# A change to a kernel

A Trainium2 kernel in raw Bass. Each change is traced through the code before it is run; then its result is given, and at the end why.

## The inputs

From the reference program:

~~~python
D_MODEL = 1024
BATCH = 1
SEQ = 1024
DEPTH = 1
HEAD = 64
RMS_EPS = 1e-6
A_WIDTH = D_MODEL
A_HEADS = A_WIDTH // HEAD
DECAY_LORA = 64
ICL_LORA = 64
GATE_LORA = 128
VRES_LORA = 32
A_COLS = 3 * A_WIDTH + DECAY_LORA + ICL_LORA + GATE_LORA
A_SPLITS = (A_WIDTH, 2 * A_WIDTH, 3 * A_WIDTH, 3 * A_WIDTH + DECAY_LORA, 3 * A_WIDTH + DECAY_LORA + ICL_LORA)
GN_EPS = 64e-5
DILATION_GROUPS = ((128, 1), (512, 4), (2048, 16))
B_HEADS_PER_GROUP = 4
B_HEADS = B_HEADS_PER_GROUP * len(DILATION_GROUPS)
B_WIDTH = B_HEADS * HEAD
B_OUT = B_HEADS_PER_GROUP * HEAD
B_COLS = 3 * B_WIDTH
DIL_BLOCK = 128
ROPE_THETA = 10000.0
C_WIDTH = D_MODEL
C_GROUPS = 8
C_CHUNK = 128
C_COLS = 2 * C_WIDTH
LN_EPS = 1e-5
N_BRANCHES = 3
GATE_COLS = N_BRANCHES * D_MODEL
IN_COLS = A_COLS + B_COLS + C_COLS + GATE_COLS
IN_SPLITS = (A_COLS, A_COLS + B_COLS, A_COLS + B_COLS + C_COLS)
N_GROUPS = 4
EXPERTS_PER_GROUP = 8
N_EXPERTS = N_GROUPS * EXPERTS_PER_GROUP
TOP_K = 2
~~~

The reference program's inputs, by name, type and shape:

~~~text
x: float32 [1, 1024, 1024]
norm_mix: float32 [1, 1024]
w_in: float32 [1, 1024, 10752]
mu_a: float32 [1, 3328]
w_decay0: float32 [1, 1024]
w_decay2: float32 [1, 64, 1024]
a0: float32 [1, 1024]
a2: float32 [1, 64, 1024]
g2: float32 [1, 128, 1024]
k_k: float32 [1, 1024]
k_a: float32 [1, 1024]
r_k: float32 [1, 16, 64]
lnx_w: float32 [1, 1024]
lnx_b: float32 [1, 1024]
vres_mu: float32 [0, 32]
vres_w1: float32 [0, 1024, 32]
vres_w2: float32 [0, 32, 1024]
vres_b: float32 [0, 1024]
sgu_ln_w: float32 [1, 1024]
sgu_ln_b: float32 [1, 1024]
sgu_ws: float32 [1, 8, 128, 128]
sgu_bs: float32 [1, 8, 128]
gate_b: float32 [1, 3, 1024]
w_pa: float32 [1, 1024, 1024]
w_pb: float32 [1, 256, 1024]
w_pc: float32 [1, 1024, 1024]
w_out: float32 [1, 1024, 1024]
norm_ffn: float32 [1, 1024]
router_grp: float32 [1, 1024, 4]
router_grp_b: float32 [1, 4]
router_exp: float32 [1, 1024, 32]
router_exp_b: float32 [1, 32]
moe_w1: float32 [1, 32, 1024, 512]
moe_w3: float32 [1, 32, 1024, 512]
moe_w2: float32 [1, 32, 512, 1024]
norm_final: float32 [1024]
~~~

## The kernel

This version passes the check below. Parts that the changes do not touch are left out, as marked.

~~~python
from contextlib import ExitStack
import concourse.bass as bass
from concourse import mybir
import numpy as np
F32 = mybir.dt.float32
I32 = mybir.dt.int32
U32 = mybir.dt.uint32
U8 = mybir.dt.uint8
ALU = mybir.AluOpType
ACT = mybir.ActivationFunctionType
AX = mybir.AxisListType
ds = bass.ds
P = 128
T = 1024
D = 1024
KT = D // P
NT = T // P
HALF = 512
HEAD = 64
A_WIDTH = D
PAIRS = A_WIDTH // P
# ... lines 22 to 33 left out
WIDE_UNITS = (*range(LEAD_UNITS), LAST_WINDOW, SIDE_UNITS - 1)
# ... lines 35 to 38 left out
A_COLS = 3 * A_WIDTH + 256
# ... lines 40 to 43 left out
C_WIDTH = D
IN_COLS = A_COLS + B_COLS + 2 * C_WIDTH + 3 * D
COL_B = A_COLS
# ... lines 47 to 52 left out
N_GROUPS = 4
PER_GROUP = 8
N_EXPERTS = N_GROUPS * PER_GROUP
FF = D // 2
SLOTS = P
HALF_SLOTS = SLOTS // 2
STATIC_EXPERTS = (0, 2, 1)
STATIC_HALVES = 2
STATIC = len(STATIC_EXPERTS)
TOP = STATIC
WHOLE = 13
SMALL = N_EXPERTS - WHOLE
UNITS = WHOLE - STATIC_HALVES // 2 + (SMALL + 1) // 2
# ... lines 66 to 68 left out
RING = 10
# ... lines 70 to 75 left out
def unit_order():
# ... lines 77 to 84 left out
    first = [(tuple(range(STATIC_HALVES)), 0)] + [((r,), r - shared) for r in range(STATIC_HALVES, STATIC)]
# ... lines 86 to 91 left out
ROWS = {}
# ... lines 93 to 97 left out
N_ROWS = _n
# ... lines 99 to 146 left out
class Steps:
    def __init__(self, sem, names, lead):
        self.sem, self.names, self.lead, self.seen = sem, names, lead, 0
    def start(self, engine):
        engine.sem_inc(self.sem, self.lead * len(self.names))
# ... lines 152 to 155 left out
    def after(self, name, i=0):
        return (i + self.lead) * len(self.names) + self.names.index(name) + 1
class Kit:
    def __init__(self, nc, tag, ctx, cleared_later=None):
        self.nc, self.tag, self.ctx, self.cleared_later = nc, tag, ctx, cleared_later
    def sb(self, name, shape, dt=F32):
        return self.ctx.enter_context(self.nc.sbuf_tensor(f"{self.tag}_{name}", shape, dt))
    def ps(self, name, shape, dt=F32):
        return self.ctx.enter_context(self.nc.psum_tensor(f"{self.tag}_{name}", shape, dt))
    def sem(self, name):
        if self.cleared_later is not None:
            self.cleared_later.append(self.nc.alloc_semaphore(f"{self.tag}_{name}"))
            return self.cleared_later[-1]
        return self.ctx.enter_context(self.nc.semaphore(f"{self.tag}_{name}"))
    def steps(self, name, names, lead=1):
        return Steps(self.sem(name), names, lead)
def weight_columns(w, col, n):
    return w[:, ds(col, n)].rearrange("(k p) n -> p k n", p=P)
def norm_block(nc, k, x, table_rows, ident_d, hT, table, ident, xt, diag, junk, stat, warm, blank, rows, pp, next_loads, next_clears, next_products):
# ... lines 175 to 182 left out
    mean, rstd, scaled, moved = (k.sem(f"norm_{n}") for n in ("mean", "rstd", "scaled", "hT"))
    turned = k.sem("norm_turned")
    prow = pp[:, 4, 0:N_ROWS]
    def bank2(b):
        return pp[:, b:b + 2, :].rearrange("p a n -> p (a n)")
    with nc.Block() as block:
# ... lines 189 to 198 left out
        def _(act):
            act.dma_start(rows, table_rows).then_inc(rows_in, 16)
            act.dma_start(ident[:, :], ident_d).then_inc(ident_in, 16)
# ... lines 202 to 220 left out
        def _(dve):
# ... lines 222 to 226 left out
            def scale(t):
                dve.wait_ge(squares, t + 1)
                dve.tensor_scalar(stat[:, t, 1:2], stat[:, t, 0:1], 1.0 / D, RMS_EPS, ALU.mult, ALU.add).then_inc(mean, 1)
# ... lines 230 to 236 left out
                dve.tensor_scalar(diag[t % 2], ident[:, :], stat[:, t, 2:3], None, ALU.mult).then_inc(scaled, 1)
# ... lines 238 to 240 left out
            dve.tensor_copy(table[:, :], prow).then_inc(table_ok, 1)
# ... lines 242 to 247 left out
        def _(pe):
# ... lines 249 to 253 left out
            pe.transpose(prow, rows, ident[0:N_ROWS, 0:N_ROWS]).then_inc(table_t, 1)
            for t in range(NT):
# ... lines 256 to 258 left out
                for kt in range(KT):
                    mm = pe.matmul(bank2(2 * (t % 2))[:, kt * P:(kt + 1) * P], xt[t][:, kt * P:(kt + 1) * P], diag[t % 2],
                                   start=True, stop=True)
                mm.then_inc(turned, 1)
                if t * P > HALF:
                    if t == HALF // P + 1:
# ... lines 265 to 271 stand in the diff
        J = NCH // 2
        NG = 2
        GJ = J // NG
        M = 2 * J
        GM = M // NG
        one_bd = spare_w[:, 0, :]
        below = k.sb("below", [P, CH + 1])
        strict, upto = below[:, 0:CH], below[:, 1:CH + 1]
        fold = spare_w[:, 1, 0:CH]
        lfold = k.sb("lfold", [P, 2, CH])
# ... lines 282 to 289 stand in the diff
        kx, v, icl, pw, pinv, kk, sq, Y, y_out = (
            k.sb(n, [P, T]) for n in ("k", "v", "icl", "pw", "pinv", "kk", "sq", "Y", "y_out"))
        sig, Bh, Kh, cs = pinv, kk, sq, pw
        bonus = [k.sb(f"bonus{u}", [P, T]) for u in range(2)]
# ... lines 294 to 301 left out
        Sf = k.sb("Sf", [P, 2, CH])
        gb = k.sb("gb", [P, GRID, GRID])
        tb = k.sb("tb", [P, GRID, GRID])
# ... lines 305 to 318 stand in the diff
        lora_mm = k.sem("lora_mm")
        lora_act = k.sem("lora_act")
        lora_dve = k.sem("lora_dve")
        omp_set = k.sem("omp_set")
# ... lines 323 to 344 left out
        PM = sems("pe", "w a v kk rk g var gram turn Z0 X4 T4 N4 X5 N5 UT ER LY S Y")
        PA = sems("act", "k r v sig icl sq P Pinv root yroot yq TT Z0 U LY")
        PV = sems("dve", "kadd kk cs ka kf radd rk2 vadd kmax rp kn kt pl Kh rt at b bt Bh bonus G UP step nb "
                         "Xf TN N5 diag E RH S0 Sf Y vm vc Yv Yp Yn Yl Yb Yg")
        mu = ROWS["mu_a"][0]
        first = ROWS["w_decay0"][0]
# ... lines 351 to 356 left out
        def bank2(b):
            return pp[:, b:b + 2, :].rearrange("p a n -> p (a n)")
# ... lines 359 to 424 left out
        def corner(u, tile, lower):
            if u == FREE_TILES:
                return wt[tile][:, HK * lower:HK * lower + HK, :]
            return raw_of(u)[:, HK * lower:HK * lower + HK, tile * P:(tile + 1) * P]
# ... lines 429 to 431 left out
        def raw_landed(engine, u):
            if u == FREE_TILES:
                engine.wait_ge(free_in, 32)
            else:
                engine.wait_ge(side_w_in[u == 1], 16 if u == 1 else 16 * (u + (u == 0) - (u > FREE_TILES)))
# ... lines 437 to 440 left out
        def projection(sp, j, p):
            sp.dma_start(wt[j], weight_columns(w_in, j * A_WIDTH + p * P, P)).then_inc(wt_in[j], 16)
# ... lines 443 to 446 left out
        def side_weights(sp, u):
            sp.dma_start(raw_of(u), weight_columns(w_in, side_place(u)[0], 2 * P)).then_inc(side_w_in[u == 1], 16)
        def first_loads(sp):
            sp.dma_start(side_raw[:, :, :], weight_columns(w_in, 3 * A_WIDTH, 2 * P)).then_inc(lora_w_in, 16)
# ... lines 451 to 481 left out
        def _(sp):
# ... lines 483 to 485 left out
            sp.wait_ge(pair_mm, pair_product(0, "M1"))
            sp.wait_ge(pair_sums, 4)
            projection(sp, 2, 0)
            def next_side(u):
                sp.wait_ge(side_mm, side_product({2: 0, FREE_TILES + 1: LAST_WINDOW}.get(u, u - 1), "M4") + 1)
                side_weights(sp, u)
            def free_tiles():
                sp.wait_ge(pair_mm, pair_product(PAIRS - 1, "M4"))
                sp.wait_ge(PM["v"], 2 * PAIRS)
                for tile in range(2):
                    col = side_place(FREE_TILES)[0] + tile * P
                    sp.dma_start(wt[tile], weight_columns(w_in, col, P)).then_inc(free_in, 16)
            for p in range(PAIRS):
                if p + 1 == PAIRS:
                    free_tiles()
                if p + 1 < PAIRS:
# ... lines 502 to 505 left out
                    sp.wait_ge(pair_mm, pair_product(p, "M4"))
# ... lines 507 to 517 left out
                sp.dma_start(gb[:, :, :], blocks_g[:, :, :]).then_inc(diag_in, 16)
                if p + 1 < PAIRS:
                    sp.wait_ge(pair_mm, pair_product(p + 1, "M1"))
# ... lines 521 to 523 left out
                sp.dma_start(blocks_t[:, :, :], tb[:, :, :]).then_inc(inv_out, 16)
                sp.wait_ge(PV["nb"], p + 1)
                sp.dma_start(blocks_n[:, :, :], nb[:, :, :]).then_inc(inv_out, 16)
                sp.wait_ge(inv_out, 32 * p + 32)
                sp.wait_ge(blank, 2 * p + 2)
                for src, place in ((blocks_t, inverse), (blocks_n, inverse_turned)):
# ... lines 530 to 533 left out
                if p >= 1:
                    sp.wait_ge(PM["g"], 2 * p)
                    lora(sp, 2, p)
                    sp.wait_ge(PV["Yg"], 2 * p)
                    sp.dma_start(ya_d[(p - 1) * P:p * P, :], y_out[:, :]).then_inc(y_stored, 16)
                for g in range(NG):
# ... lines 540 to 545 stand in the diff
                sp.wait_ge(side_stored[n], 16 * count * SIDE_UNITS)
            sp.wait_ge(y_stored, 16 * PAIRS)
            sp.wait_ge(w0_in, 16)
        @block.tensor
        def _(pe):
            def project(bank, w, h):
                for kt in range(KT):
                    mm = pe.matmul(pp[:, bank, :], w[:, kt, :], hT[:, kt, h * HALF:(h + 1) * HALF],
# ... lines 554 to 560 left out
            B11, B21, B22 = hT[:, 0:HK, 0:HALF], hT[:, HK:KT, 0:HALF], hT[:, HK:KT, HALF:T]
# ... lines 562 to 565 left out
            def ready(u, name):
# ... lines 567 to 603 left out
                if name == "M1" and u == LAST_WINDOW:
                    pe.wait_ge(PV["Yg"], 2 * PAIRS - 4)
# ... lines 606 to 633 left out
            def paired(p, name):
# ... lines 635 to 637 left out
                if name == "M2":
# ... lines 639 to 641 left out
                    if p >= 3:
                        pe.wait_ge(PV["Yg"], 2 * p - 4)
# ... lines 644 to 684 left out
            def project_v(p, h):
# ... lines 686 to 690 left out
                project(V_BANK[h], wt[2], h).then_inc(PM["v"], 1)
# ... lines 692 to 699 left out
            def lora_g(p, banks=(5, 6)):
# ... lines 701 to 703 left out
                elif p + 1 < PAIRS:
                    pe.wait_ge(PV["Yg"], 2 * p)
                for h in range(2):
                    across(banks[h], lw[:, 2, :], lo[:, 1, :], h).then_inc(PM["g"], 1)
            def sum_var(p, banks=(0, 1)):
# ... lines 709 to 711 left out
                if p + 1 == PAIRS:
                    pe.wait_ge(PV["Yg"], 2 * p)
                head_sums(banks, y_out).then_inc(PM["var"], 1)
# ... lines 715 to 777 left out
            def chunks(p, g):
# ... lines 779 to 811 left out
                t4.then_inc(PM["T4"], 1)
# ... lines 813 to 911 left out
            for p in range(PAIRS):
# ... lines 913 to 918 left out
                if p + 1 < PAIRS:
# ... lines 920 to 927 left out
                    paired(p + 1, "M5")
                    paired(p + 1, "M4")
                    paired(p + 1, "M3")
# ... lines 931 to 940 left out
                    chunks(p, g)
            pe.wait_ge(PV["Y"], 2 * PAIRS)
            lora_g(PAIRS - 1, (0, 3))
# ... lines 944 to 949 stand in the diff
                product, dst = {"x": ("M2", half(kx, 0)), "e1": ("M6", half(kx, 1)), "e2": ("M7", half(r_of(p), 1)),
                                "C21": ("M4", half(r_of(p), 0))}[name]
                act.wait_ge(pair_mm, pair_product(p, product))
# ... lines 953 to 956 left out
                act.activation(dst, pp[:, PAIR_BANK[product], :], ACT.Copy).then_inc(pair_copied, 1)
# ... lines 958 to 967 left out
            def shifted_k(p):
# ... lines 969 to 971 left out
                act.activation(scr[:, 1:T], kx[:, 0:T - 1], ACT.Copy, scale=column(MU_K, p)).then_inc(PA["k"], 1)
            def shifted_r(p):
# ... lines 974 to 976 left out
                act.activation(scr[:, 1:T], r_of(p)[:, 0:T - 1], ACT.Copy, scale=column(MU_R, p)).then_inc(PA["r"], 1)
# ... lines 978 to 1102 left out
            def chunks(p, g):
# ... lines 1104 to 1120 left out
                act.activation(LY[:, :, :, :, :].rearrange("p c y j n -> p (c y j n)"), bank2(2), ACT.Copy).then_inc(PA["LY"], 1)
# ... lines 1122 to 1212 left out
        def _(dve):
            dve.tensor_scalar(lom[:, :], table[:, mu + 24:mu + 26], -1.0, 1.0, ALU.mult, ALU.add).then_inc(lora_dve, 1)
            dve.tensor_scalar(omp[:, :], table[:, first:first + 8 * N_PAIR], -1.0, 1.0, ALU.mult, ALU.add).then_inc(omp_set, 1)
            B11, B12, B21, B22 = (hT[:, HK * lower:HK * lower + HK, h * HALF:(h + 1) * HALF] for lower in range(2) for h in range(2))
# ... lines 1217 to 1227 left out
            def pair_add(p, name):
                product, copy, dst = {"C11": ("M1", "x", half(kx, 0)), "C22": ("M5", "e2", half(r_of(p), 1)),
# ... lines 1230 to 1261 left out
            def side_add(u, name):
                dst, product, after = {"C11": ("x", "M2" if u in WIDE_UNITS else "M1", "x"), "F": ("e1", "M5", "e1"),
# ... lines 1264 to 1286 left out
                dve.tensor_scalar(rn[:, :], icl[:, :], column(K_A, p), rest(K_A, p), ALU.mult, ALU.add).then_inc(PV["ka"], 1)
# ... lines 1288 to 1396 left out
            def variance(p):
                dve.wait_ge(PM["var"], p + 1)
                dve.tensor_scalar(y_out[:, :], bank2(0 if p + 1 < PAIRS else 5), 1.0 / HEAD, GN_EPS, ALU.mult, ALU.add).then_inc(PV["Yv"], 1)
# ... lines 1400 to 1409 left out
            def gated(p):
                dve.wait_ge(PV["Yb"], p + 1)
                for h in range(2):
                    dve.wait_ge(PM["g"], 2 * p + h + 1)
                    dve.tensor_tensor(half(y_out, h), half(Y, h), pp[:, 5 + h if p + 1 < PAIRS else 3 * h, :], ALU.mult).then_inc(PV["Yg"], 1)
# ... lines 1415 to 1432 left out
            def chunks(p, g, other):
# ... lines 1434 to 1446 left out
                dve.wait_ge(PM["T4"], n + 1)
# ... lines 1448 to 1493 left out
                if g == 0 and p:
                    dve.wait_ge(PV["Yb"], p)
                    dve.wait_ge(PV["Yg"], 2 * p)
# ... lines 1497 to 1575 left out
            side_add(SIDE_UNITS - 1, "C22")
            side_add(SIDE_UNITS - 1, "C12")
    nc.clear_and_free_semaphores(marks)
    nc.all_engine_barrier()
# ... lines 1580 to 1586 stand in the diff
        NQK = 2 * B_WIDTH // P
        UNITS_QK = NQK // 2
        HK = KT // 2
        VB = 4
        w = k.sb("w", [P, 2, KT, P])
        wv = k.sb("wv", [P, KT, B_OUT])
        causal = k.sb("causal", [P, P])
        vb = [k.sb(f"vb{u}", [P, C_WIDTH])[:, :] for u in range(2)] + [rows[:, u, :] for u in range(2)]
        t2, cos, sin, lnw, lnb = (rows[:, i, :] for i in range(2, 7))
        tmp, wsT, bias = (rows[:, i, :].rearrange("p (g n) -> p g n", g=GROUPS) for i in range(7, 10))
# ... lines 1597 to 1603 stand in the diff
        ln_in = k.sem("ln_in")
# ... lines 1605 to 1611 stand in the diff
        values_mm = k.sem("values_mm")
        values_out = k.sem("values_out")
        zero = cos
        zero_set = k.sem("zero_set")
        zeros_out = k.sem("zeros_out")
        ws_mm = k.sem("ws_mm")
# ... lines 1618 to 1622 left out
        V = {n: k.sem(f"dve_{n}") for n in ("sin", "cos", "rot", "stats", "mean", "eps", "rstd", "norm", "w", "b", "bias", "out")}
        marks = {}
        block = ctx.enter_context(nc.Block())
# ... lines 1626 to 1632 stand in the diff
            return pp[:, b:b + 2, :].rearrange("p a n -> p (a n)")
# ... lines 1634 to 1653 stand in the diff
            def op(ins, name):
                count[0] += 1
                marks[name] = count[0]
                ins.then_inc(sums, 1)
            def after(name):
                dve.wait_ge(sums, marks[name])
            def weight_sums(q):
                a, b = 2 * q, 2 * q + 1
                s1, s2, s3, s4 = Ss[q % 2]
                weights_landed(dve, a)
                weights_landed(dve, b)
                if q >= 2:
                    dve.wait_ge(mm_done, product(q - 2, "M7"))
                op(dve.tensor_tensor(s1, corner(b, 0), corner(b, 1), ALU.add), f"S1{q}")
                op(dve.tensor_tensor(s3, corner(a, 0), corner(b, 0), ALU.subtract), f"S3{q}")
# ... lines 1669 to 1672 left out
            def rotary(n):
# ... lines 1674 to 1677 left out
                dve.tensor_tensor(QK[:, n, :], QK[:, n, :], cos[:, :], ALU.mult).then_inc(V["cos"], 1)
                dve.wait_ge(V["sin"], n + 1)
                dve.wait_ge(V["cos"], n + 1)
                dve.tensor_tensor(QK[:, n, :], QK[:, n, :], t2[:, :], ALU.add).then_inc(V["rot"], 1)
            def normalise(t):
# ... lines 1683 to 1690 left out
                if t == 0:
                    dve.wait_ge(const_in, 48)
                    dve.wait_ge(ws_mm, 1)
                    dve.tensor_tensor(wsT[:, :, :], bank2(6).rearrange("p (g n) -> p g n", g=GROUPS),
                                      causal[:, :].unsqueeze(1).to_broadcast([P, GROUPS, P]), ALU.mult).then_inc(ws_ok, 1)
# ... lines 1696 to 1699 left out
                dve.tensor_scalar(x, x, ag[u][:, 0:1], rs[u][:, 0:1], ALU.subtract,
# ... lines 1701 to 1705 left out
            def gate(t):
                if t == 0:
                    dve.wait_ge(u_act, GROUPS)
                dve.wait_ge(mixed, t + 1)
                if t >= 1:
                    dve.wait_ge(V["out"], t)
                dve.tensor_tensor(tmp[:, :, :], bank2(6).rearrange("p (g n) -> p g n", g=GROUPS), bias[:, :, :],
                                  ALU.add).then_inc(V["bias"], 1)
# ... lines 1714 to 1726 stand in the diff
                dve.wait_ge(mm_done, product(q, "M2"))
                op(dve.tensor_tensor(QK[:, a, columns(0)], m, bank(q, "M2"), ALU.add), f"C11{q}")
                if 1 <= q <= VB:
                    normalise(q - 1)
                dve.wait_ge(mm_done, product(q, "M6"))
                op(dve.tensor_tensor(QK[:, a, columns(1)], m, bank(q, "M6"), ALU.add), f"E1{q}")
# ... lines 1733 to 1736 left out
                dve.wait_ge(mm_done, product(q, "M7"))
                after(f"E1{q}")
                op(dve.tensor_tensor(QK[:, b, columns(0)], QK[:, a, columns(1)], bank(q, "M7"), ALU.add), f"E2{q}")
                op(dve.tensor_tensor(QK[:, a, columns(1)], QK[:, a, columns(1)], bank(q, "M5"), ALU.add), f"F{q}")
                after(f"E2{q}")
                op(dve.tensor_tensor(QK[:, b, columns(1)], QK[:, b, columns(0)], bank(q, "M5"), ALU.add), f"C22{q}")
                after(f"F{q}")
                op(dve.tensor_tensor(QK[:, a, columns(1)], QK[:, a, columns(1)], bank(q, "M3"), ALU.add), f"C12{q}")
                after(f"C22{q}")
                dve.wait_ge(mm_done, product(q, "M4"))
                op(dve.tensor_tensor(QK[:, b, columns(0)], QK[:, b, columns(0)], bank(q, "M4"), ALU.add), f"C21{q}")
# ... lines 1748 to 1757 left out
        def _(sp):
            def weights(n):
                sp.dma_start(tiles[n % 4], weight_columns(w_in, COL_B + n * P, P)).then_inc(w_s[n % 4], 16)
            def value_weights(dst, g):
# ... lines 1762 to 1768 stand in the diff
                sp.dma_start(dst, cd[src]).then_inc(const_in, 16)
            for t in range(VB):
                value_rows(t)
            for dst, src in ((lnw[:, :], ln_w), (lnb[:, :], ln_b), (bias[:, :, :].rearrange("p g t -> p (g t)"), bs)):
                sp.dma_start(dst, src.partition_broadcast(P)).then_inc(ln_in, 16)
            def swap(n):
                if n:
                    sp.wait_ge(V["rot"], n)
                for a in range(4):
                    b = a ^ 1
                    sp.dma_start(t2[32 * a:32 * a + 32, :], QK[32 * b:32 * b + 32, n, :]).then_inc(swapped, 16)
            for q in range(UNITS_QK):
                sp.wait_ge(sums, marks[f"C12{q}"])
                swap(2 * q)
                sp.wait_ge(mm_done, product(q, "M4"))
# ... lines 1784 to 1788 left out
                else:
                    for h in range(2):
                        sp.dma_start(yC[:, 4 * h:4 * h + 4, :], z_u[h * HALF:(h + 1) * HALF, :].rearrange("(k p) t -> p k t", p=P)).then_inc(u_in[h], 16)
                    value_weights(wv[:, :, :], 1)
                sp.wait_ge(sums, marks[f"C21{q}"])
                swap(2 * q + 1)
            sp.dma_start(w0, weight_columns(w_pc, 0, P)).then_inc(w0_in, 16)
            for t in range(VB, NT):
# ... lines 1797 to 1803 left out
                for b in range((t - VB) * share, (t - VB + 1) * share):
                    sp.dma_start(y_extra[b * SLOTS:(b + 1) * SLOTS, :], zero).then_inc(zeros_out, 16)
            sp.wait_ge(zeros_out, 16 * MAX_EXTRA)
            sp.wait_ge(w0_in, 32)
        @block.gpsimd
        def _(pool):
            pool.wait_ge(V["rot"], NQK)
            pool.memset(zero, 0.0).then_inc(zero_set, 1)
# ... lines 1812 to 1821 stand in the diff
                for c in range(HK):
                    mm = pe.matmul(bank(q, name), left[:, c, :], right[:, c, :], start=c == 0, stop=c == HK - 1)
                mm.then_inc(mm_done, 1)
            def mix(t):
# ... lines 1826 to 1830 left out
                for g in range(GROUPS):
                    mm = pe.matmul(bank2(6)[:, g * P:(g + 1) * P], vb[t % VB][:, g * P:(g + 1) * P], wsT[:, g, :],
                                   start=True, stop=True)
                mm.then_inc(mixed, 1)
            def values(n):
                g = n // 8
                name = ("M2", "M6", "M7", "M5", "M3", "M4")[n % QKV_BANKS]
                if n % 8 == 0:
                    pe.wait_ge(wv_s[g], 16)
                if n < QKV_BANKS:
                    pe.wait_ge(sums, marks[f"{QKV_LAST_READ[name]}{UNITS_QK - 1}"])
                else:
                    pe.wait_ge(values_out, n - QKV_BANKS + 1)
                src = wv[:, :, :] if g == 1 else pair_values()
                for kt in range(KT):
                    mm = pe.matmul(bank(UNITS_QK - 1, name)[:, 0:B_OUT], tile_tokens(hT[:, kt, :], n), src[:, kt, :],
                                   start=kt == 0, stop=kt == KT - 1)
                mm.then_inc(values_mm, 1)
# ... lines 1849 to 1875 stand in the diff
                    mix((n - 4) // 2)
        @block.scalar
        def _(act):
# ... lines 1879 to 1881 left out
            def gelu_channel(kt):
                act.wait_ge(u_in[kt // 4], 16)
                act.activation(yC[:, kt, :], yC[:, kt, :], ACT.Gelu).then_inc(u_act, 1)
# ... lines 1885 to 1887 left out
            for q in range(UNITS_QK):
                act.wait_ge(mm_done, product(q, "M1"))
                if q >= 2:
                    act.wait_ge(sums, marks[f"E1{q - 2}"])
                act.activation(m1[q % 2], bank(q, "M1"), ACT.Copy).then_inc(m1_s, 1)
# ... lines 1893 to 1895 left out
            for n in range(24):
                act.wait_ge(values_mm, n + 1)
                name = ("M2", "M6", "M7", "M5", "M3", "M4")[n % QKV_BANKS]
                act.activation(VS[:, n, :], bank(UNITS_QK - 1, name)[:, 0:B_OUT], ACT.Copy).then_inc(values_out, 1)
# ... lines 1900 to 1922 left out
def attention_tiles():
    tiles = []
    for group, first, count, windows, blk in SEGMENTS:
        tiles += [(group, first + i, windows, blk) for i in range(max(count, 1))]
    return tiles
def phase_attend(nc, cd, scratch, z_gate, w_pc, ya_d, QK, VS, ident, table, yA, yB, yC, mT, w_pa, w_pb, wp0, wp0_in, w0_in):
    with ExitStack() as ctx:
# ... lines 1930 to 1947 left out
        pp = k.ps("pp", [P, 8, HALF])
# ... lines 1949 to 1959 left out
        PV = k.sem("weighted")
# ... lines 1961 to 1994 left out
        def _(sp):
            sp.dma_start(mask_two[:, :], cd["mask_two"]).then_inc(const_in, 16)
            sp.dma_start(mask_pair[:, :], cd["mask_pair"]).then_inc(const_in, 16)
            def weights(kt):
                sp.dma_start(wp[kt % 2][:, :, :], weight_columns(w_pc, kt * P, P)).then_inc(wp_in[kt % 2], 16)
# ... lines 2000 to 2004 left out
            for r in range(ROUNDS):
# ... lines 2006 to 2010 left out
                if 2 <= r < 6:
                    part = slice(2 * (r - 2), 2 * (r - 1))
                    sp.dma_start(yA[:, part, :], ya_d.rearrange("(k p) t -> p k t", p=P)[:, part, :]).then_inc(ya_in, 16)
# ... lines 2014 to 2025 left out
            sp.dma_start(wp0[:, 0:KT, :], weight_columns(w_pa, 0, P)).then_inc(wp0_in, 16)
            sp.dma_start(wp0[:, KT:, :], weight_columns(w_pb, 0, P)).then_inc(wp0_in, 16)
# ... lines 2028 to 2030 left out
        def _(pe):
            def quarters():
                for n in range(2 * KT):
                    kt, h = n // 2, n % 2
                    for quarter in range(4):
                        if quarter == 0:
                            if h == 0 and kt:
                                pe.wait_ge(wp_in[kt % 2], 16 * ((kt + 1) // 2))
                            elif h == 0:
                                pe.wait_ge(w0_in, 32)
# ... lines 2041 to 2198 left out
def phase_merge(nc, z_gates, w_pa, w_pb, yA, yB, table, mT, w_out, wo, wo_in, wp0, wp0_in, spare):
    with ExitStack() as ctx:
        k = Kit(nc, "merge", ctx)
        Q = KT // 2
        HK = KT // 2
        zg = [k.sb(f"zg{u}", [P, 2, T]) for u in range(2)]
        wp = [wp0] + [k.sb(f"wp{u}", [P, KT + 2, P]) for u in range(1, 4)]
        T1, T2, T3, T4 = (spare[:, i // 2, (i % 2) * HK * HALF:(i % 2 + 1) * HK * HALF].rearrange("p (k n) -> p k n", k=HK) for i in range(4))
# ... lines 2207 to 2209 left out
        pp = k.ps("pp", [P, 8, HALF])
        w_s = [wp0_in] + [k.sem(f"w_s{u}") for u in range(1, 4)]
        g_s = [k.sem(f"g_s{u}") for u in range(2)]
        mm_done = k.sem("products")
# ... lines 2214 to 2218 left out
        marks = {}
        def product(q, name):
            return len(MERGE_ORDER) * q + MERGE_ORDER.index(name) + 1
        def bank(q, name):
            return pp[:, (product(q, name) - 1) % 8, :]
        def corner(kt, lower):
            return wp[kt % 4][:, HK * lower:HK * lower + HK, :]
        def columns(h):
            return slice(h * HALF, (h + 1) * HALF)
        B11, B12, B21, B22 = (yA[:, HK * lower:HK * lower + HK, columns(h)] for lower in range(2) for h in range(2))
# ... lines 2229 to 2231 left out
            def op(ins, name):
                count[0] += 1
                marks[name] = count[0]
                ins.then_inc(V, 1)
            def after(name):
                dve.wait_ge(V, marks[name])
# ... lines 2238 to 2269 left out
            op(dve.tensor_tensor(T1, B12, B11, ALU.subtract), "T1")
            weight_sums(0)
            after("T1")
            op(dve.tensor_tensor(T2, B22, T1, ALU.subtract), "T2")
            op(dve.tensor_tensor(T3, B22, B12, ALU.subtract), "T3")
            after("T2")
            op(dve.tensor_tensor(T4, B21, T2, ALU.subtract), "T4")
# ... lines 2277 to 2282 left out
                op(dve.tensor_tensor(e3[u], m1[u], bank(q, "M2"), ALU.add), f"C11{q}")
# ... lines 2284 to 2288 left out
                op(dve.tensor_tensor(e1[u], m1[u], bank(q, "M6"), ALU.add), f"E1{q}")
# ... lines 2290 to 2294 left out
                op(dve.tensor_tensor(e3[u], e1[u], bank(q, "M7"), ALU.add), f"E2{q}")
                after(f"E2{q}")
                op(dve.tensor_tensor(e1[u], e1[u], bank(q, "M5"), ALU.add), f"F{q}")
                op(dve.tensor_tensor(m1[u], e3[u], bank(q, "M5"), ALU.add), f"C22{q}")
                after(f"F{q}")
                op(dve.tensor_tensor(e1[u], e1[u], bank(q, "M3"), ALU.add), f"C12{q}")
# ... lines 2301 to 2308 left out
                op(dve.tensor_tensor(e3[u], e3[u], bank(q, "M4"), ALU.add), f"C21{q}")
# ... lines 2310 to 2340 left out
        def _(pe):
# ... lines 2342 to 2346 left out
            def multiply(q, name, left, right):
                out = claim(q, name)
                for c in range(HK):
                    mm = pe.matmul(out, left[:, c, :], right[:, c, :], start=c == 0, stop=c == HK - 1)
                mm.then_inc(mm_done, 1)
# ... lines 2352 to 2394 left out
def phase_out(nc, x, wr_g, wr_e, rb_g, rb_e, norm_ffn, cd, mT, wo, wo_in, free, ident, x2_d, h2_d, nf,
              slot_u, wts, unit_i, extra_i, tok_u, moe):
    with ExitStack() as ctx:
# ... lines 2398 to 2420 left out
        pp = moe["pp"]
# ... lines 2422 to 2430 left out
        first = k.sem("first")
# ... lines 2432 to 2435 left out
        marks, step = moe["marks"], moe["step"]
# ... lines 2437 to 2440 left out
        def bank2(b):
            return pp[:, b:b + 2, :].rearrange("p a n -> p (a n)")
# ... lines 2443 to 2516 left out
            link(dve.tensor_copy(tok_u[:, 0:2], pp[:, 0:2, 0:1].rearrange("p b o -> p (b o)")), "first")
# ... lines 2518 to 2632 left out
def phase_experts(nc, moe, w_d, h2_d, y_d, x2_d, x2, nf, ident, tok_u, unit_i, extra_i, slot_u, wts, norm_final, out, spare):
    with ExitStack() as ctx:
# ... lines 2635 to 2643 left out
        pp = moe["pp"]
# ... lines 2645 to 2650 left out
        ex, sums = k.sb("ex", [P, NT, N_GROUPS + 1]), k.sb("sums", [P, NT, 3])
# ... lines 2652 to 2658 left out
        C, marks, step = moe["routed"], moe["marks"], moe["step"]
        ids_set, placed, ranked, exps = (k.sem(n) for n in ("ids_set", "placed", "ranked", "exps"))
        xg, x_s, ring, w_s = moe["xg"], moe["x_s"], moe["ring"], moe["w_s"]
# ... lines 2662 to 2685 left out
        def bank2(b):
            return pp[:, b:b + 2, :].rearrange("p a n -> p (a n)")
# ... lines 2688 to 2893 left out
        def _(pool):
# ... lines 2895 to 2907 left out
            def body(i):
                pool.wait_ge(M.sem, M.after("turn", i - 1))
                pool.tensor_copy(ix[:, :], tok_u[:, ds(i + UNITS, 1)]).then_inc(Q.mark("ix"), 1)
                pool.wait_ge(Q.sem, Q.after("ix", i))
                pool.sem_inc(more_go, 1)
                pool.indirect_dma_start(xg[0][:, :], None, h2_d, bass.IndirectOffsetOnAxis(ap=ix[:, :], axis=0)).then_inc(more_x, 16)
# ... lines 2914 to 2924 left out
        def _(pe):
            def turn(n):
                pe.wait_ge(x_s[n % 2], 16 * (n // 2) + 16)
# ... lines 2928 to 2949 left out
            def lower(n):
# ... lines 2951 to 2963 left out
            def spin(n):
                pe.wait_ge(w_s[0], 16)
# ... lines 2966 to 3034 left out
        def _(act):
# ... lines 3036 to 3038 left out
            for n in range(N + 1):
# ... lines 3040 to 3044 left out
                if n:
# ... lines 3046 to 3049 left out
                    act.activation(yo[u][:, :], bank2(6), ACT.Copy).then_inc(copied, 1)
                    act.wait_ge(copied, m + 1)
                    act.dma_start(y_d[BLOCK_OF[m] * SLOTS:(BLOCK_OF[m] + 1) * SLOTS, :], yo[u][:, :]).then_inc(y_s[u], 16)
            A.start(act)
            act.sem_inc(more_y, 16)
            def body(i):
                act.wait_ge(hid_s, N)
                act.wait_ge(y_s[0], 16 * ((N + 1) // 2))
                act.wait_ge(M.sem, M.after("w1", i))
# ... lines 3059 to 3062 left out
                act.activation(yo[0][:, :], bank2(6), ACT.Copy).then_inc(A.mark("y"), 1)
                act.wait_ge(A.sem, A.after("y", i))
                act.dma_start(y_d[ds((i + UNITS) * SLOTS, SLOTS), :], yo[0][:, :]).then_inc(more_y, 16)
            each(act, body)
            for t in range(NT):
                if t in PE_TILES:
                    act.wait_ge(summed, PE_TILES.index(t) + 1)
# ... lines 3070 to 3077 left out
def program(nc, d, c, out):
    with ExitStack() as ctx:
        k = Kit(nc, "main", ctx)
        ident = k.sb("ident", [P, P])
        table = k.sb("table", [P, N_ROWS])
# ... lines 3083 to 3085 left out
        tok_u = k.sb("tok_u", [P, UNITS + MAX_EXTRA], U32)
        unit_i = k.sb("unit_i", [P, 1], I32)
        nf = k.sb("nf", [P, KT])
        with ExitStack() as mixers:
# ... lines 3090 to 3119 stand in the diff
                moe["LG"], moe["g8"], moe["e8"] = (kw.sb(name, [P, NT, n]) for name, n in (("LG", 40), ("g8", 8), ("e8", 8)))
                moe["chosen"] = kw.sb("chosen", [P, 3, NT, N_EXPERTS])
                moe["pp"], moe["routed"], moe["marks"], moe["step"] = kw.ps("pp", [P, 8, HALF]), kw.sem("routed"), {}, [0]
                moe["pos"] = moe["pp"][:, 7, 0:NT * N_EXPERTS].rearrange("p (t e) -> p t e", t=NT)
                moe["tot_col"] = moe["pp"][0:N_EXPERTS, 2, 0:N_EXPERTS]
                moe["tot"] = moe["pp"][:, 4, HALF - N_EXPERTS:HALF]
                def fetch(engine, i):
                    w, rank = expert_loads()[0][i]
                    assert rank < STATIC
                    dst = ring[i].rearrange("p (k n) -> p k n", k=KT if w != "w2" else FF // P)
                    engine.dma_start(dst, w_d[w][STATIC_EXPERTS[rank]].rearrange("(p k) n -> p k n", p=P)).then_inc(moe["w_s"][i], 16)
                moe["fetch"] = fetch
                phase_out(nc, d["x"], d["router_grp"], d["router_exp"], d["router_grp_b"], d["router_exp_b"], d["norm_ffn"], c,
                          mT, wo, wo_in, yAB, ident, d["x2"], d["h2"], nf, slot_u, wts, unit_i, extra_i, tok_u, moe)
                phase_experts(nc, moe, w_d, d["h2"], d["y"], d["x2"], mT, nf, ident, tok_u, unit_i, extra_i, slot_u, wts, d["norm_final"], out,
# ... lines 3135 to 3163 left out
~~~

## The check

Each version is built for the chip and then run in the instruction-level simulator with its race detector on. The run must end, and the outputs must be finite and agree with the reference within bounds. A version can fail by a data race, a semaphore race, a deadlock, NaN or inf, wrong values, a read of memory that it has not written, or a refusal by the build. The simulator fills memory that was never written with NaN and refuses most reads of bytes that still belong to an earlier tile.

## Change 1, to the kernel above

~~~diff
--- before.py
+++ after.py
@@ -265,7 +265,7 @@
                         pe.wait_ge(moved, HALF // P)
                         pe.wait_ge(table_ok, 1)
                     next_products(pe, t - HALF // P - 1)
-def phase_rwkv(nc, x, table_rows, w_in, w_decay2, a2, g2, cd, hT, table, ident, ya_d, z_channel, z_token, blocks_g, blocks_t, blocks_n, w0, spare_w, w0_in):
+def phase_rwkv(nc, pp, x, table_rows, w_in, w_decay2, a2, g2, cd, hT, table, ident, ya_d, z_channel, z_token, blocks_g, blocks_t, blocks_n, w0, spare_w, w0_in, w1, w1_in, qkv_mm, TS):
     marks = []
     with ExitStack() as ctx:
         k = Kit(nc, "rwkv", ctx, marks)
@@ -282,8 +282,7 @@
         running = k.sb("running", [P, T], U8)
         lo = k.sb("lo", [P, 2, T])
         lom = k.sb("lom", [P, 2])
-        wt_kv = k.sb("wt_kv", [P, KT, P])
-        wt = (w0, wt_kv[:, :, :], wt_kv[:, :, :])
+        wt = (w0, w1[:, :, :], w1[:, :, :])
         lw = k.sb("lw", [P, 3, P])
         omp = k.sb("omp", [P, 8 * N_PAIR])
         RA = k.sb("RA", [P, 3, T])
@@ -305,14 +304,12 @@
         nb = k.sb("nb", [P, GRID, GRID])
         prod = Xf[:, :, :].rearrange("p m n -> p (m n)")[:, 0:GRID * GRID]
         HK = KT // 2
-        TS = k.sb("TS", [P, 4, HK, HALF])
         T1, T2, T3, T4 = (TS[:, i, :, :] for i in range(4))
         side_raw = k.sb("side_raw", [P, KT, 2 * P])
         side_sum = k.sb("side_sum", [P, 3, HK, P])
         vmean = k.sb("vmean", [P, M])
         side_z = {n: k.sb(f"side_z{n}", [P, HALF]) for n in ("x", "e1", "e2")}
         scr = LY[:, :, :, :, :].rearrange("p c y j n -> p (c y j n)")
-        pp = k.ps("pp", [P, 8, HALF])
         const_in = k.sem("const_in")
         lora_w_in = k.sem("lora_w_in")
         cleared = k.sem("cleared")
@@ -540,6 +537,7 @@
                     next_side(stage_unit(p, g) + 1)
             sp.wait_ge(side_mm, side_product(FREE_TILES, "M4") + 1)
             sp.dma_start(w0, weight_columns(w_in, COL_B, P)).then_inc(w0_in, 16)
+            sp.dma_start(w1[:, :, :], weight_columns(w_in, COL_B + P, P)).then_inc(w1_in, 16)
             sp.wait_ge(PV["Yg"], 2 * PAIRS)
             sp.dma_start(ya_d[(PAIRS - 1) * P:PAIRS * P, :], y_out[:, :]).then_inc(y_stored, 16)
             for n, count in (("x", 2), ("e1", 1), ("e2", 1)):
@@ -944,6 +942,12 @@
             side(4)
             sum_var(PAIRS - 1, (5, 6))
             side(4 * SIDE_STEPS - 4)
+            pe.wait_ge(w0_in, 16)
+            pe.wait_ge(PV["Yg"], 2 * PAIRS)
+            for name, rows in (("M1", B11), ("M2", B21)):
+                for c in range(HK):
+                    mm = pe.matmul(pp[:, QKV_ORDER.index(name), :], w0[:, HK * (name == "M2") + c, :], rows[:, c, :], start=c == 0, stop=c == HK - 1)
+                mm.then_inc(qkv_mm, 1)
         @block.scalar
         def _(act):
             def pair_copy_to(p, name):
@@ -1580,7 +1584,8 @@
 QKV_ORDER = ["M1", "M2", "M5", "M6", "M3", "M7", "M4"]
 QKV_LAST_READ = {"M1": "M1", "M2": "C11", "M5": "C22", "M6": "E1", "M3": "C12", "M7": "E2", "M4": "C21"}
 QKV_BANKS = 6
-def phase_qkv(nc, w_in, w_pc, w0, w0_in, z_u, z_v, ws, bs, ln_w, ln_b, cd, hT, ident, QK, VS, yC, y_extra, rows):
+QKV_FIRST = ["M1", "M2", "M4", "M5", "M6", "M3", "M7"]
+def phase_qkv(nc, pp, w_in, w_pc, w0, w0_in, z_u, z_v, ws, bs, ln_w, ln_b, cd, hT, ident, QK, VS, yC, y_extra, rows, w1, w1_in, mm_done, token_sums):
     with ExitStack() as ctx:
         k = Kit(nc, "qkv", ctx)
         GROUPS = C_WIDTH // P
@@ -1597,7 +1602,6 @@
         st = [k.sb(f"st{u}", [P, 2, 6]) for u in range(2)]
         ag = [k.sb(f"ag{u}", [P, 2]) for u in range(2)]
         rs = [k.sb(f"rs{u}", [P, 1]) for u in range(2)]
-        pp = k.ps("pp", [P, 8, HALF])
         w_s = [k.sem(f"w_s{u}") for u in range(4)]
         wv_s = [k.sem(f"wv_s{g}") for g in range(3)]
         const_in = k.sem("const_in")
@@ -1605,7 +1609,6 @@
         ws_in = k.sem("ws_in")
         v_in = [k.sem(f"v_in{u}") for u in range(VB)]
         u_in = [k.sem(f"u_in{h}") for h in range(2)]
-        mm_done = k.sem("products")
         sums = k.sem("sums")
         m1_s = k.sem("m1_copied")
         swapped = k.sem("swapped")
@@ -1626,7 +1629,7 @@
         free = VS[:, :, :].rearrange("p t n -> p (t n)")
         Ss = [[free[:, (4 * u + i) * HALF:(4 * u + i + 1) * HALF].rearrange("p (k n) -> p k n", k=HK) for i in range(4)] for u in range(2)]
         m1 = [free[:, (8 + u) * HALF:(9 + u) * HALF] for u in range(2)]
-        T1, T2, T3, T4 = (yC[:, 2 * i:2 * i + 2, :].rearrange("p a n -> p (a n)").rearrange("p (k n) -> p k n", k=HK) for i in range(4))
+        T1, T2, T3, T4 = (token_sums[:, i, :, :] for i in range(4))
         tiles = [w[:, 0, :, :], w[:, 1, :, :]] + [wv[:, :, :].rearrange("p k n -> p (k n)")[:, u * KT * P:(u + 1) * KT * P]
                                                   .rearrange("p (k n) -> p k n", k=KT) for u in range(2)]
         def bank2(b):
@@ -1634,20 +1637,22 @@
         def pair_values():
             return w[:, :, :, :].rearrange("p a k n -> p (a k n)").rearrange("p (k n) -> p k n", n=B_OUT)
         def product(q, name):
-            return len(QKV_ORDER) * q + QKV_ORDER.index(name) + 1
+            return len(QKV_ORDER) * q + (QKV_ORDER if q else QKV_FIRST).index(name) + 1
         def bank(q, name):
-            return pp[:, (product(q, name) - 1) % QKV_BANKS, :]
+            if (q, name) == (0, "M4"):
+                return pp[:, QKV_BANKS, :]
+            return pp[:, (len(QKV_ORDER) * q + QKV_ORDER.index(name)) % QKV_BANKS, :]
         def corner(n, lower):
-            tile = tiles[n % 4] if n else w0
+            tile = tiles[n % 4] if n > 1 else (w0, w1)[n]
             return tile[:, HK * lower:HK * lower + HK, :]
         def columns(h):
             return slice(h * HALF, (h + 1) * HALF)
         def weights_landed(engine, n):
-            if n:
-                engine.wait_ge(w_s[n % 4], 16 * (n // 4) + (16 if n % 4 else 0))
+            if n > 1:
+                engine.wait_ge(w_s[n % 4], 16 * (n // 4) + (16 if n % 4 > 1 else 0))
             else:
-                engine.wait_ge(w0_in, 16)
-        B11, B12, B21, B22 = (hT[:, HK * lower:HK * lower + HK, columns(h)] for lower in range(2) for h in range(2))
+                engine.wait_ge((w0_in, w1_in)[n], 16)
+        B11, B21, B22 = hT[:, 0:HK, columns(0)], hT[:, HK:KT, columns(0)], hT[:, HK:KT, columns(1)]
         @block.vector
         def _(dve):
             count = [0]
@@ -1714,13 +1719,7 @@
                 dve.wait_ge(V["bias"], t + 1)
                 y = yC[:, :, t * P:(t + 1) * P]
                 dve.tensor_tensor(y, tmp[:, :, :], y, ALU.mult).then_inc(V["out"], 1)
-            op(dve.tensor_tensor(T1, B12, B11, ALU.subtract), "T1")
             weight_sums(0)
-            after("T1")
-            op(dve.tensor_tensor(T2, B22, T1, ALU.subtract), "T2")
-            op(dve.tensor_tensor(T3, B22, B12, ALU.subtract), "T3")
-            after("T2")
-            op(dve.tensor_tensor(T4, B21, T2, ALU.subtract), "T4")
             for q in range(UNITS_QK):
                 a, b, m = 2 * q, 2 * q + 1, m1[q % 2]
                 dve.wait_ge(m1_s, q + 1)
@@ -1762,7 +1761,7 @@
                 sp.dma_start(dst, weight_columns(w_in, COL_B + 2 * B_WIDTH + g * B_OUT, B_OUT)).then_inc(wv_s[g], 16)
             def value_rows(t):
                 sp.dma_start(vb[t % VB], z_v[t * P:(t + 1) * P, :]).then_inc(v_in[t % VB], 16)
-            for n in range(1, 4):
+            for n in range(2, 4):
                 weights(n)
             sp.dma_start(tmp[:, :, :], ws.rearrange("g t s -> t g s")).then_inc(ws_in, 16)
             for dst, src in ((cos, "rope_cos"), (sin, "rope_sin"), (causal[:, :], "causal")):
@@ -1812,10 +1811,10 @@
         @block.tensor
         def _(pe):
             def multiply(q, name, left, right):
-                n = product(q, name) - 1 - QKV_BANKS
-                if n >= 0:
+                n = len(QKV_ORDER) * q + QKV_ORDER.index(name) - QKV_BANKS
+                if n >= 0 and (q, name) != (0, "M4"):
                     read = QKV_LAST_READ[QKV_ORDER[n % len(QKV_ORDER)]]
-                    if read == "M1":
+                    if read == "M1" or n == QKV_BANKS:
                         pe.wait_ge(m1_s, n // len(QKV_ORDER) + 1)
                     else:
                         pe.wait_ge(sums, marks[f"{read}{n // len(QKV_ORDER)}"])
@@ -1849,27 +1848,29 @@
             for q in range(UNITS_QK):
                 a, b = 2 * q, 2 * q + 1
                 s1, s2, s3, s4 = Ss[q % 2]
-                weights_landed(pe, a)
-                multiply(q, "M1", corner(a, 0), B11)
-                multiply(q, "M2", corner(a, 1), B21)
+                if q:
+                    weights_landed(pe, a)
+                    multiply(q, "M1", corner(a, 0), B11)
+                    multiply(q, "M2", corner(a, 1), B21)
+                else:
+                    weights_landed(pe, b)
+                    multiply(q, "M4", corner(b, 1), T4)
+                if q == 1:
+                    pe.wait_ge(ws_in, 16)
+                    pe.wait_ge(sums, marks["C210"])
+                    for g in range(GROUPS):
+                        mm = pe.transpose(bank2(6)[:, g * P:(g + 1) * P], tmp[:, g, :], ident[:, :])
+                    mm.then_inc(ws_mm, 1)
                 pe.wait_ge(sums, marks[f"S1{q}"])
-                pe.wait_ge(sums, marks["T1"])
                 multiply(q, "M5", s1, T1)
                 pe.wait_ge(sums, marks[f"S2{q}"])
-                pe.wait_ge(sums, marks["T2"])
                 multiply(q, "M6", s2, T2)
                 pe.wait_ge(sums, marks[f"S4{q}"])
                 multiply(q, "M3", s4, B22)
-                pe.wait_ge(sums, marks["T3"])
                 multiply(q, "M7", s3, T3)
-                pe.wait_ge(sums, marks["T4"])
-                weights_landed(pe, b)
-                multiply(q, "M4", corner(b, 1), T4)
-                if q == 0:
-                    pe.wait_ge(ws_in, 16)
-                    for g in range(GROUPS):
-                        mm = pe.transpose(bank2(6)[:, g * P:(g + 1) * P], tmp[:, g, :], ident[:, :])
-                    mm.then_inc(ws_mm, 1)
+                if q:
+                    weights_landed(pe, b)
+                    multiply(q, "M4", corner(b, 1), T4)
             for n in range(24):
                 values(n)
                 if n >= 4 and n % 2 == 0 and (n - 4) // 2 < NT:
@@ -3090,30 +3091,36 @@
             k = Kit(nc, "mix", mixers)
             hT = k.sb("hT", [P, KT, T])
             wp0, wp0_in, w0_in = k.sb("wp0", [P, KT + 2, P]), k.sem("wp0_in"), k.sem("w0_in")
-            phase_rwkv(nc, d["x"], d["rows"], d["w_in"], d["w_decay2"], d["a2"], d["g2"], c, hT, table, ident, d["ya"],
-                       d["z_channel"], d["z_token"], d["blocks_g"], d["blocks_t"], d["blocks_n"], wp0[:, 0:KT, :], wp0[:, KT:, :], w0_in)
+            w1, w1_in, qkv_mm = k.sb("w1", [P, KT, P]), k.sem("w1_in"), k.sem("qkv_products")
+            yC = k.sb("yC", [P, C_WIDTH // P, T])
+            token_sums = yC[:, :, :].rearrange("p a n -> p (a n)").rearrange("p (i k n) -> p i k n", i=4, n=HALF)
+            banks = ExitStack()
+            pp = Kit(nc, "first", banks).ps("pp", [P, 8, HALF])
+            phase_rwkv(nc, pp, d["x"], d["rows"], d["w_in"], d["w_decay2"], d["a2"], d["g2"], c, hT, table, ident, d["ya"],
+                       d["z_channel"], d["z_token"], d["blocks_g"], d["blocks_t"], d["blocks_n"], wp0[:, 0:KT, :], wp0[:, KT:, :], w0_in, w1, w1_in, qkv_mm, token_sums)
             yAB = k.sb("yAB", [P, PAIRS + B_OUT // P, T])
             with ExitStack() as attention:
                 ka = Kit(nc, "att", attention)
                 QK = ka.sb("QK", [P, 2 * B_WIDTH // P, T])
                 VS = ka.sb("VS", [P, 24, B_OUT])
-                yC = ka.sb("yC", [P, C_WIDTH // P, T])
-                phase_qkv(nc, d["w_in"], d["w_pc"], wp0[:, 0:KT, :], w0_in, d["z_channel"][3 * D:, :], d["z_token"], d["sgu_ws"], d["sgu_bs"], d["sgu_ln_w"], d["sgu_ln_b"],
-                          c, hT, ident, QK, VS, yC, d["y"][UNITS * SLOTS:, :], yAB)
+                phase_qkv(nc, pp, d["w_in"], d["w_pc"], wp0[:, 0:KT, :], w0_in, d["z_channel"][3 * D:, :], d["z_token"], d["sgu_ws"], d["sgu_bs"], d["sgu_ln_w"], d["sgu_ln_b"],
+                          c, hT, ident, QK, VS, yC, d["y"][UNITS * SLOTS:, :], yAB, w1, w1_in, qkv_mm, token_sums)
+                banks.close()
                 mT, yA, yB = hT, yAB[:, 0:PAIRS, :], yAB[:, PAIRS:, :]
                 phase_attend(nc, c, d["attn"], d["z_channel"][2 * D:3 * D, :], d["w_pc"], d["ya"], QK, VS, ident, table, yA, yB, yC, mT, d["w_pa"], d["w_pb"], wp0, wp0_in, w0_in)
             with ExitStack() as weights:
                 kw = Kit(nc, "moe", weights)
-                own_ring = kw.sb("ring", [P, RING - 4, KT * FF])
-                ring = [own_ring[:, s, :] for s in range(RING - 4)]
+                own_ring = kw.sb("ring", [P, RING - 6, KT * FF])
+                ring = [own_ring[:, s, :] for s in range(RING - 6)]
+                ring += [yC[:, 4 * s:4 * s + 4, :].rearrange("p k n -> p (k n)") for s in range(2)]
                 ring += [mT[:, 4 * s:4 * s + 4, :].rearrange("p k n -> p (k n)") for s in range(2)]
                 ring += [yAB[:, 4 * s:4 * s + 4, :].rearrange("p k n -> p (k n)") for s in range(2)]
-                wo = own_ring[:, 4:6, :].rearrange("p s (k n) -> p (s k) n", n=D)
+                wo = yC[:, :, :]
                 wo_in = kw.sem("wo_in")
                 phase_merge(nc, d["z_channel"], d["w_pa"], d["w_pb"], yA, yB, table, mT, d["w_out"], wo, wo_in, wp0, wp0_in, own_ring[:, 0:4, :])
                 w_d = {"w1": d["moe_w1"], "w3": d["moe_w3"], "w2": d["moe_w2"]}
                 moe = {"ring": ring, "extra_i": extra_i, "w_s": [kw.sem(f"w_s{s}") for s in range(RING)],
-                       "x_s": [kw.sem(f"x_s{u}") for u in range(2)], "xg": [kw.sb(f"xg{u}", [P, D]) for u in range(2)]}
+                       "x_s": [kw.sem(f"x_s{u}") for u in range(2)], "xg": [w1[:, :, :].rearrange("p k n -> p (k n)"), kw.sb("xg1", [P, D])[:, :]]}
                 moe["lists"] = {name: kw.sb(name, [P, ROUTE_TABLES[name]])
                                 for name in ("extra_ids", "expert_ids", "thresholds", "block_start", "slot_back", "token_ids", "ones", "rank_key", "rank_col")}
                 moe["ones"] = moe["lists"]["ones"]
~~~

### Trace

1. The hunks in order.
- `phase_rwkv` takes `pp, w1, w1_in, qkv_mm, TS`.
- `wt_kv` is dropped and `w1` becomes `wt[1]` and `wt[2]`.
- The local `TS` (32 KiB) and the local `pp` are dropped.
- SP adds a load of `w1` with `w1_in`.
- PE adds q=0 products M1 and M2, into banks 0 and 1, incrementing `qkv_mm`.
- `QKV_FIRST` is new and `phase_qkv` has a new signature.
- In `phase_qkv`, the local `pp` and `mm_done` go, and T1..T4 come from `token_sums`.
- `product`, `bank`, `corner`, `weights_landed` and the B views are rewritten.
- The DVE T sums are removed, and the weight loads start at n=2.
- `multiply` has new guards, and the PE order for q=0 changes, with the transposes moved to q=1.
- `program` allocates `w1` and `yC` in `mix`, opens `pp` once, shrinks the ring from 6 to 4 own slots, puts `wo` in `yC` and `xg[0]` in `w1`.

2. Product counts. `qkv_mm` gets 2 increments in rwkv. For q=0, `product` gives M1=1, M2=2, M4=3, M5=4, M6=5, M3=6, M7=7. The PE order in qkv for q=0 is M4, M5, M6, M3, M7, which matches. For q=1, M1=8 up to M4=14, the old order. DVE waits for M2 (2), M6 (5), M7 (7) and M4 (3). F and C22 read M5 (4) and C12 reads M3 (6), both covered by 7. Counts close.

3. PSUM banks, q=0: M1 0, M2 1, M5 2, M6 3, M3 4, M7 5, M4 6. For q=1:
- M1 has index 7, bank 1, n=1, and waits C11 of q=0.
- M2 takes bank 2 after C22, M5 bank 3 after E1, M6 bank 4 after C12, M3 bank 5 after E2.
- M7 has index 12, bank 0, n=6. The old occupant there is now M1 of q=0, and `n == QKV_BANKS` waits `m1_s` for 1, which is ACT's copy of it.
- M4 has index 13, bank 1, n=7, and waits `m1_s` for 2.
A middle trip, q=2 M1: index 14, bank 2, n=8, waits C11 of q=1, which read M2 in bank 2. All correct.

4. The transposes use banks 6 and 7. Bank 6 holds M4 of q=0, last read by C21. `pe.wait_ge(sums, marks["C210"])` closes that. Can it deadlock? C21 of q=0 needs only q=0 products, issued earlier on PE. DVE's `normalise(0)` waits `ws_mm` after C11 of q=1, and q=1's M1 and M2 are issued before the transposes. No cycle.

5. Weight tiles. n=0 and n=1 live in `w0` and `w1`. n=2 and n=3 wait 16 on `w_s[2]` and `w_s[3]`. n=4 and n=5 are now the first loads on `w_s[0]` and `w_s[1]`: 16*1+0 = 16. n=6 waits 32. SP's wait for `product(0, "M4")` is now only 3, earlier than before. Can a load after it overwrite a live tile? The loads for n=4 and n=5 enter `tiles[0]` and `tiles[1]`, which q=0 no longer reads. Closed by `(w0, w1)[n]`.

6. T sums. qkv reads T1..T4 from `token_sums`, written in rwkv as its `TS` views. The `yC` flattening with i=4, n=512 gives [P, 4, 4, 512], the same shape. The rwkv lines that form T1..T4 are left out. The old qkv formed them with B12 and B22 of the same `hT`, and rwkv's DVE holds the same four B views; the printed lines show no different sign. The z_u loads into `yC` come in the last q after its M4, which is still last for q>0.

7. The `w1` load in rwkv follows `side_product(FREE_TILES, "M4") + 1`, the guard `w0` uses, and M4 names the second tile's lower corner, so its direct product read is covered. Its arrival is awaited by `weights_landed(…, 1)` on `w1_in`. DVE readers of that tile are in left-out lines.

8. The PE tail in rwkv. Bank 0 was last written by `lora_g(PAIRS - 1, (0, 3))` and read by `gated`; `PV["Yg"] >= 2 * PAIRS` closes it. Bank 1: does a final side unit use it while DVE's trailing `side_add(..., "C22")` and `"C12"` read? The side bank table is left out, so this stays undecided. The operands `w0` and `hT` are ready after `w0_in >= 16`.

9. Space. `w1` replaces `wt_kv` in rwkv and `yC` replaces `TS`, so rwkv is level. In qkv `yC` already existed, but `wt_kv` had been released there and `w1` now lives on: +4096 bytes. Bytes per partition while `phase_qkv` is open, all F32:
- `hT` 32768, `wp0` 10*128*4 = 5120, `w1` 4096, `yC` 32768: 74752.
- `yAB` 10*1024*4 = 40960: 115712.
- `QK` 12*1024*4 = 49152: 164864.
- `VS` 24*256*4 = 24576: 189440.
- `ident` 512: 189952.
- `w` 8192, `wv` 8192, `causal` 512, the two `vb` tiles 8192: 215040.
`table`, `st`, `ag`, `rs`, `tok_u`, `nf` come on top. The Trainium skill's SBUF page gives 224 KiB active less 16 KiB of DMA descriptor scratch, about 208 KiB = 212992 bytes. The sum is 2048 bytes above that before the small tables. Without `w1` it was 210944, below the limit by 2048, so the constant agrees with the passing code.

10. Does anything overlap to lower that sum? `t2`, `cos`, `tmp`, `bias` and two `vb` entries are views of `rows` = `yAB` and were not added again. `token_sums` is a view of `yC`. T, Ss and `m1` are views. `w1` is not released before the end of `mixers`. The sum stands.

11. The merge phase: `hT` 32768, `wp0` 5120, `w1` 4096, `yC` 32768, `yAB` 40960, own ring 4*16384 = 65536, `zg` 2*8192 = 16384, three `wp` tiles 15360, `ident` 512. Total 213504, again over 212992 before `table`. The old total was 209408. `xg[0]` in `w1` recovers its 4 KiB only after merge. The qkv phase overflows first.

12. `wo = yC[:, :, :]` matches the old [P, 8, 1024] form, and ring slots 4 and 5 are the same bytes as `wo`, as before. `xg[0]` is an AP of [P, 1024] and `xg[0][:, :]` indexes it. These close.

13. Weighing. Counts, banks and weight waits hold. Bank 1 in the rwkv tail is a possible race on unseen lines. Two phases exceed the usable SBUF by printed allocations, which is met at build time before anything runs. The remaining doubt is whether the left-out builder setup keeps the full 16 KiB scratch. The forecast is a refusal for lack of SBUF space when `phase_qkv` allocates its tiles.

Verdict before the run: the build refuses it (chance of passing: 35 in 100).

### Result

The version passed the check. It also gave the right result on a Trainium2 chip.

## Why change 1 passed

A near version read memory that it had not written, or went out of bounds:

~~~text
RuntimeError: Attempt to read data for psum tensor qkv_pp (id: 2) accessed memory that's potentially conflicting with
  - rwkv_pp (line 164, 
~~~

From that version to this one (the hunks that bear on the fault; 2 others are left out):

~~~diff
--- before.py
+++ after.py
@@ -266,5 +266,5 @@
                         pe.wait_ge(table_ok, 1)
                     next_products(pe, t - HALF // P - 1)
-def phase_rwkv(nc, x, table_rows, w_in, w_decay2, a2, g2, cd, hT, table, ident, ya_d, z_channel, z_token, blocks_g, blocks_t, blocks_n, w0, spare_w, w0_in, w1, w1_in, qkv_mm, TS):
+def phase_rwkv(nc, pp, x, table_rows, w_in, w_decay2, a2, g2, cd, hT, table, ident, ya_d, z_channel, z_token, blocks_g, blocks_t, blocks_n, w0, spare_w, w0_in, w1, w1_in, qkv_mm, TS):
     marks = []
     with ExitStack() as ctx:
@@ -1587,5 +1586,5 @@
 QKV_BANKS = 6
 QKV_FIRST = ["M1", "M2", "M4", "M5", "M6", "M3", "M7"]
-def phase_qkv(nc, w_in, w_pc, w0, w0_in, z_u, z_v, ws, bs, ln_w, ln_b, cd, hT, ident, QK, VS, yC, y_extra, rows, w1, w1_in, mm_done, token_sums):
+def phase_qkv(nc, pp, w_in, w_pc, w0, w0_in, z_u, z_v, ws, bs, ln_w, ln_b, cd, hT, ident, QK, VS, yC, y_extra, rows, w1, w1_in, mm_done, token_sums):
     with ExitStack() as ctx:
         k = Kit(nc, "qkv", ctx)
@@ -3097,5 +3095,7 @@
             yC = k.sb("yC", [P, C_WIDTH // P, T])
             token_sums = yC[:, :, :].rearrange("p a n -> p (a n)").rearrange("p (i k n) -> p i k n", i=4, n=HALF)
-            phase_rwkv(nc, d["x"], d["rows"], d["w_in"], d["w_decay2"], d["a2"], d["g2"], c, hT, table, ident, d["ya"],
+            banks = ExitStack()
+            pp = Kit(nc, "first", banks).ps("pp", [P, 8, HALF])
+            phase_rwkv(nc, pp, d["x"], d["rows"], d["w_in"], d["w_decay2"], d["a2"], d["g2"], c, hT, table, ident, d["ya"],
                        d["z_channel"], d["z_token"], d["blocks_g"], d["blocks_t"], d["blocks_n"], wp0[:, 0:KT, :], wp0[:, KT:, :], w0_in, w1, w1_in, qkv_mm, token_sums)
             yAB = k.sb("yAB", [P, PAIRS + B_OUT // P, T])
@@ -3104,6 +3104,7 @@
                 QK = ka.sb("QK", [P, 2 * B_WIDTH // P, T])
                 VS = ka.sb("VS", [P, 24, B_OUT])
-                phase_qkv(nc, d["w_in"], d["w_pc"], wp0[:, 0:KT, :], w0_in, d["z_channel"][3 * D:, :], d["z_token"], d["sgu_ws"], d["sgu_bs"], d["sgu_ln_w"], d["sgu_ln_b"],
+                phase_qkv(nc, pp, d["w_in"], d["w_pc"], wp0[:, 0:KT, :], w0_in, d["z_channel"][3 * D:, :], d["z_token"], d["sgu_ws"], d["sgu_bs"], d["sgu_ln_w"], d["sgu_ln_b"],
                           c, hT, ident, QK, VS, yC, d["y"][UNITS * SLOTS:, :], yAB, w1, w1_in, qkv_mm, token_sums)
+                banks.close()
                 mT, yA, yB = hT, yAB[:, 0:PAIRS, :], yAB[:, PAIRS:, :]
                 phase_attend(nc, c, d["attn"], d["z_channel"][2 * D:3 * D, :], d["w_pc"], d["ya"], QK, VS, ident, table, yA, yB, yC, mT, d["w_pa"], d["w_pb"], wp0, wp0_in, w0_in)
~~~

The change makes two phases share PSUM data. At the end of rwkv, PE writes the q=0 products M1 and M2 with `pp[:, QKV_ORDER.index(name), :]`, and qkv reads them through `bank(0, "M1")` and `bank(0, "M2")`. This is safe only if both names mean one live tensor. `pp = Kit(nc, "first", banks).ps("pp", [P, 8, HALF])` is passed to both phases, and `banks.close()` comes only after `phase_qkv`.

The near version kept `pp = k.ps("pp", [P, 8, HALF])` in each phase. Its products went into `rwkv_pp` and its reads named `qkv_pp`, which is the pair in the message. The reading instruction is not named; likely it is ACT's copy of M1. The deciding rule comes from the check: most reads of bytes that still belong to an earlier tile are refused.

The other conditions that the printed lines show hold too; bank 1 at the end of rwkv rests on left-out lines. `pe.wait_ge(PV["Yg"], 2 * PAIRS)` protects bank 0 from the last `gated` reads, and `qkv_mm` carries counts 1 and 2 into `product`. Later, q=1's M7 reuses bank 0 only after ACT's copy of M1, through `n == QKV_BANKS`. No chip run of the near version is shown; its bytes may well have been the same, so that fault may be the checker's only.

The trace in hindsight. Steps 9, 11 and 13 decided wrongly. The sums recount correctly: 215040 bytes in qkv and 213504 in merge. What was assumed is that 212992 is a hard build limit. The Trainium skill's SBUF page says "about" 208 KiB, after a 16 KiB scratch for software-generated descriptors. The version built with at least 215040 bytes, so that figure did not bind here, and 224 KiB (229376) is not exceeded. Step 9's remark that the old total "agrees with the passing code" proved nothing, since a sum under a limit does not confirm the limit. Step 13 named the doubt about the scratch, yet still forecast a refusal.

No step asked which tensor owns the carried products. Step 3 checked bank indices, but not that writer and reader use one `pp`. The removed `k.ps` lines and the place of `banks.close()` showed it.

Step 8's bank 1 doubt concerned lines of the passing version itself. The race detector reported nothing there, which does not prove the chip safe, and the one chip result was right.

To carry over. When a change carries PSUM results from one phase into the next, check that writer and reader use the same allocation and that it stays open until the last read. Do not forecast a refusal from an SBUF total that exceeds only the approximate 208 KiB figure while it is open whether the builder setup keeps the full 16 KiB scratch.
